# A change to a kernel

A Trainium2 kernel in raw Bass. Each change is traced through the code before it is run; then its result is given, and at the end why.

## The inputs

From the reference program:

~~~python
D_MODEL = 1024
BATCH = 1
SEQ = 256
DEPTH = 2
N_HEADS = 16
HEAD_DIM = D_MODEL // N_HEADS
N_MIXERS = 2
GRID_W = 64
NA_ROWS = 8
NA_COLS = 16
DIL_GROUPS = ((128, 1), (512, 4), (2048, 16))
N_GROUPS = len(DIL_GROUPS)
BAND_BLOCK = 128
D_FF = -(-8 * D_MODEL // (3 * 256)) * 256
RMS_EPS = 1e-6
NEG_INF = -1e30
N_A_LAYERS = (DEPTH + 1) // 2
N_B_LAYERS = DEPTH // 2
DEPTH_2 = 1
CTX_LEN = 256
N_MOD = 6
ADA_SCALE = 0.5
LN_EPS = 1e-5
DN_ALPHA = (2 * DEPTH_2) ** 0.25
DN_BETA = (8 * DEPTH_2) ** -0.25
SSD_HEADS = 8
SSD_HEAD_DIM = 64
SSD_INNER = SSD_HEADS * SSD_HEAD_DIM
SSD_GROUPS = 2
SSD_STATE = 128
SSD_CONV = 3
SSD_CHUNK = 128
SSD_XBC = SSD_INNER + 2 * SSD_GROUPS * SSD_STATE
RWKV_HEADS = 4
RWKV_HEAD_DIM = 64
RWKV_WIDTH = RWKV_HEADS * RWKV_HEAD_DIM
RWKV_DECAY_LORA = 64
RWKV_ICLR_LORA = 64
RWKV_GATE_LORA = 128
RWKV_COLS = 3 * RWKV_WIDTH + 2 * RWKV_DECAY_LORA + 2 * RWKV_ICLR_LORA + RWKV_GATE_LORA
RWKV_LNX_EPS = 64e-5
GLA_HEADS = 4
GLA_KEY_DIM = 32
def setup_inputs(seed=0):
    out = dict(first_inputs(seed))
    for name, value in second_inputs(seed + 1).items():
        if name != "x":
            out[name + "_2"] = value
    return out
def setup_inputs(seed=0):
    import zlib
    import numpy as np
    out = dict(_drawn_inputs(seed))
    spreads = {}
    factors = {'ctx_2': 16.051,
     'c_ctx_2': 5.481,
     'ada_b_2': 2.754,
     'ssd_conv_b_2': 56.67,
     'ssd_dt_bias_2': 37.24,
     'ssd_a_log_2': 30.752,
     'ssd_d_2': 170.854,
     'ssd_norm_w_2': 45.488,
     'rwkv_mu_2': 3.347,
     'rwkv_w0_2': 11.426,
     'rwkv_w2_2': 58.982,
     'rwkv_a0_2': 8.0,
     'rwkv_a2_2': 7.732,
     'rwkv_kk_2': 200.0,
     'rwkv_ka_2': 6.956,
     'rwkv_rk_2': 5.953,
     'rwkv_lnx_w_2': 200.0,
     'rwkv_lnx_b_2': 200.0,
     'gla_gu_2': 17.46,
     'gla_gb_2': 24.003,
     'gla_norm_w_2': 200.0,
     'ln2_b_2': 2.804}
    for name, (base, spread) in spreads.items():
        noise = np.random.default_rng([zlib.crc32(name.encode()), seed]).standard_normal(out[name].shape)
        drawn = base * np.exp(spread * noise) if base else spread * noise
        out[name] = jnp.asarray(drawn.astype(out[name].dtype))
    for name, factor in factors.items():
        out[name] = (out[name] * factor).astype(out[name].dtype)
    return out
~~~

## The kernel

This version passes the check below. Parts that the changes do not touch are left out, as marked.

~~~python
from contextlib import ExitStack
import numpy as np
import concourse.bass as bass
from concourse import mybir
F32 = mybir.dt.float32
F32R = mybir.dt.float32r
I32 = mybir.dt.int32
BF16 = mybir.dt.bfloat16
ALU = mybir.AluOpType
ACT = mybir.ActivationFunctionType
X = mybir.AxisListType.X
P = 128
D = 1024
KC = D // P
SEQ = 256
CTX = 256
NT = SEQ // P
ALL = CTX + SEQ
DEPTH = 2
HEADS = 16
HD = 64
# ... lines 22 to 25 left out
GROUPS = 3
# ... lines 27 to 32 left out
SLOTS = 6
# ... lines 34 to 54 left out
VCOL, VCOL_N = offsets([("conv_w", 24), ("conv_b", 8), ("mu", 36), ("rwkv_a0", 4), ("rwkv_kk", 2), ("rwkv_ka", 2),
                        ("rwkv_rk", 2), ("one_less_ka", 2)])
VROW, VROW_N = offsets([("rwkv_w0", 512), ("dt_bias", 16), ("a_log", 16), ("ssd_d", 8), ("ssd_norm_w", 512),
# ... lines 58 to 61 left out
        for part in range(2):
# ... lines 63 to 100 left out
SECOND_USE = {
# ... lines 102 to 105 left out
    "na_scaled": ("dil_max", 0), "dil_max": ("dil_max", 16), "na_biased": ("dil_biased", 0), "dil_biased": ("dil_biased", 16), "sh_down": ("dil_scores", 16),
    "ranked": ("dil_exp", 32), "placed": ("dil_turned", 32), "places_turned": ("dil_biased", 48),
    "spare_n": ("dil_pT", 32), "spare_end": ("dil_pv", 16), "spare_of": ("dil_o", 16), "spares": ("dil_max", 48),
    "spare_rows": ("gl_sums", 2), "mx_up": ("gl_lev", 14), "mx_hid": ("gl_q_n", 14), "mx_silu": ("gl_k_n", 14),
    "mx_y": ("gl_S_n", 6), "sh_added": ("gl_sc", 16), "x_final": ("mod_T", 8), "y_taken4": ("mod_rows0", 256), "y_taken5": ("mod_rows1", 256), "y1": ("gl_acc_n", 16),
    "hid_turned": ("gl_pv", 2), "hid_T": ("gl_decay", 6), "one_hot": ("gl_adds", 2), "row8_at": ("gl_kt", 2), "x_gathered": ("gl_kdec", 2), "xg": ("sd_xde_n", 6), "stored": ("x_in", 16), "sh_up_in": ("na_bias_in", 96), "sh_down_in": ("gain_b", 64), "up_in0": ("consts", 48),
    "up_in1": ("mod_in", 128), "down_in0": ("rk_tri", 32), "down_in1": ("stage_in", 64), "y_out0": ("router_in", 16), "y_out1": ("slot_loaded0", 384),
    "x_saved": ("gl_la", 1), "slot_toks": ("gl_ln", 1), "slot_at": ("gl_z", 1),
    "rk_z": ("sd_h_n", 6), "rk_za": ("sd_adds", 6),
    "y_filled": ("mod_silu", 1), "rk_tanh": ("gl_na", 1), "rk_v": ("sd_e", 1),
    "y_taken0": ("spare_up_in", 1024), "y_taken1": ("spare_down_in", 512)}
def constants():
    p = np.arange(P)[:, None]
    i = np.arange(P)[None, :]
    f = {}
    f["ident"] = (p == i)
# ... lines 122 to 128 left out
    for d in range(2):
        inc = (p <= i) if d == 0 else (p >= i)
        f[f"cum{d}"] = inc
        f[f"rest{d}"] = ~inc
        mid = (p % 64 <= 31) if d == 0 else (p % 64 >= 32)
        exc = (p < i) if d == 0 else (p > i)
        f[f"rk_inc{d}"] = (same & inc).astype(int) - (same & mid)
        f[f"rk_exc{d}"] = (same & exc).astype(int) - (same & mid)
        f[f"rk_tail{d}"] = (p // 64 == col) & ~mid
# ... lines 138 to 166 left out
    for d in range(2):
        inc = (p <= i) if d == 0 else (p >= i)
# ... lines 169 to 195 left out
def program(nc, d, out, names):
    ctx = ExitStack()
    sems = {}
    def S(name):
        name = SECOND_USE.get(name, (name, 0))[0]
        if name not in sems:
            sems[name] = ctx.enter_context(nc.semaphore(name))
        return sems[name]
# ... lines 204 to 208 left out
    psum = ctx.enter_context(nc.psum_tensor("psum", [P, 8, 512], F32))
# ... lines 210 to 229 left out
    def bank(b, n=512, off=0):
        return psum[:, b, off:off + n]
# ... lines 232 to 235 left out
    cst = alloc(sum(n for _, n in names.values()))
# ... lines 237 to 240 left out
    ident = C("ident")
# ... lines 242 to 269 left out
    hid_hi_f, hid_hi = both("hid_hi", hid_at, 2, 2 * SEQ)
# ... lines 271 to 277 left out
    def cols(w, n0, n=256):
        return w.rearrange("(p c) n -> p c n", p=P)[:, :, n0:n0 + n]
    def slot(n, c, w):
        return ring[:, n % SLOTS, 0:c * w].rearrange("p (c w) -> p c w", c=c)
    sp_items, pe_items = [0], [0]
    def load(sp, src, c, w):
        n = sp_items[0]
        sp_items[0] += 1
        if n >= SLOTS:
            sp.wait_ge(S("item_used"), n - SLOTS + 1)
        sp.dma_start(slot(n, c, w), src).then_inc(S(f"slot_loaded{n % SLOTS}"), 16)
    def take(pe, c, w):
        n = pe_items[0]
        pe_items[0] += 1
        pe.wait_ge(S(f"slot_loaded{n % SLOTS}"), 16 * (n // SLOTS + 1))
# ... lines 293 to 305 left out
    def hi_act(act, n, i=None):
        load_no = 16 * (n // SLOTS + 1)
        act.wait_ge(S(f"slot_loaded{n % SLOTS}"), load_no if i is None else 16 * i + load_no)
        used = n - HI + 1
        if used > 0:
            act.wait_ge(S("item_used"), used if i is None else 6 * i + used)
        act.activation(w_hi[n % HI][:, 0, :], ring[:, n % SLOTS, :], ACT.Copy).then_inc(S("w_hi"), 1)
# ... lines 313 to 326 left out
    def ctx_root_act(act):
        act.wait_ge(S("norm_var"), 1)
        act.activation(stat[:, 1, 0:NT], stat[:, 0, 0:2 * NT].rearrange("p (t s) -> p t s", s=2)[:, :, 1],
                       ACT.Sqrt, bias=ln_eps, scale=1.0).then_inc(S("norm_root"), 1)
    def ctx_rows_dve(dve):
        dve.wait_ge(S("stage_in"), 16 * 3)
# ... lines 333 to 375 left out
    def x_out(eng, c):
        eng.wait_ge(S("norm_turned"), 4 * 5 + c // 2 + 1)
        scale, shift, o = modT[:, 1, 0, c:c + 1], modT[:, 0, 0, c:c + 1], uT[:, c, CTX:ALL]
# ... lines 379 to 401 left out
    def rms_hi_act(act, gain, first, turned=False):
        k = norm_n["act"]
        norm_n["act"] += 1
        for q in range(4):
            act.wait_ge(S("norm_turned"), 4 * k + q + 1)
            for c in (2 * q, 2 * q + 1):
# ... lines 408 to 410 left out
                act.activation(o, i, ACT.Copy, scale=gain[:, c:c + 1]).then_inc(S("norm_T"), 1)
# ... lines 412 to 427 left out
    def rms_turn_pe(pe, first, between=None):
        k = norm_n["pe"]
        norm_n["pe"] += 1
        if k > RMS_NORMS:
            pe.wait_ge(S("norm_T"), KC * k)
        for t in range(NT):
            if t and between:
                between()
            pe.wait_ge(S("norm_rows"), NT * k + t + 1)
            rows = xn[:, t, :].rearrange("p (i c) -> p c i", c=KC)
            for q in range(4):
                for c in (2 * q, 2 * q + 1):
                    ins = pe.transpose(turned_bank(first, c)[:, t * P:(t + 1) * P], rows[:, c, :], ident)
                if t == NT - 1:
                    ins.then_inc(S("norm_turned"), 1)
    def fill_pe(pe, out, lhs, rhs, n):
        for _ in range(n):
            pe.matmul(out, lhs, rhs, start=True, stop=True, skip_group_check=True)
    def fill_x_pe(pe, b, n):
        fill_pe(pe, bank(b), x_hi[:, 0, 0:P], x_hi[:, 0:2, :].rearrange("p c s -> p (c s)"), n)
# ... lines 448 to 454 left out
    def rows_product(pe, key, parts):
        for i in range(D // 256):
            w = take_split(pe, KC, 256)
            for t in range(NT):
# ... lines 459 to 465 left out
                if i == D // 256 - 1:
                    ins.then_inc(S(("rows_first", "item_used")[t]), 1)
            if i < D // 256 - 1:
                ins.then_inc(S("item_used"), 1)
    res_n = {"act": 0, "dve": 0}
    def residual_act(act, item_count):
# ... lines 472 to 474 left out
        for t in range(NT):
            if t == 0:
                act.wait_ge(*at("rows_first", k + 1))
            else:
                act.wait_ge(S("item_used"), item_count)
# ... lines 480 to 492 left out
    def experts_sp(sp, n, up, down):
# ... lines 494 to 500 left out
        with sp.Fori(1, (n - 1) // 2) as i:
            for j in range(2):
                srcs = list(up(2 * i + 1 + j)) + [down(2 * i + j)]
                for m, w in enumerate(srcs):
                    q = n0 + 3 * j + m
                    sp.wait_ge(S("item_used"), 6 * i + (q - SLOTS + 1))
                    c, wd = (KC, 256) if m < 2 else (2, D)
                    sp.dma_start(slot(q, c, wd), w).then_inc(S(f"slot_loaded{q % SLOTS}"), 16)
        sp_items[0] = n0 + 6 * ((n - 1) // 2)
        load(sp, down(n - 1), 2, D)
    EX_BASE = {"ff0": 0, "ff1": N_FF}
    def experts_pe(pe, tag, n, late=None):
# ... lines 513 to 518 left out
        def up(e, m, i, static):
            for k in range(2):
# ... lines 521 to 529 left out
                ins.then_inc(S("item_used"), 1)
        def down(e, m, i, parity, first, last):
# ... lines 532 to 541 left out
            ins.then_inc(S("item_used"), 1)
# ... lines 543 to 555 left out
    def experts_act(act, tag, n, base, late=None):
# ... lines 557 to 559 left out
        def silu(e, used, first):
            act.wait_ge(S("item_used"), used)
# ... lines 562 to 579 left out
    def experts_dve(dve, tag, n, base, beside=None, late=None):
# ... lines 581 to 584 left out
        def one(e, used, parity):
            dve.wait_ge(S("ex_silu"), e + (eb + 1))
            done = 2 * e + cb
            dve.wait_ge(S("item_used"), used)
            dve.tensor_tensor(gate_act, gate_act, bank(1), ALU.mult).then_inc(S("ex_chain"), 1)
            dve.wait_ge(S("ex_chain"), done + 1)
            dve.tensor_copy(hid_hi[:, parity, :], gate_act).then_inc(S("ex_chain"), 1)
# ... lines 592 to 626 left out
    dil_qk = [[alloc(GROUPS, 2, SEQ) for _ in range(2)] for _ in range(2)]
# ... lines 628 to 651 left out
    PAIRS2 = HEADS
# ... lines 653 to 657 left out
    def na_pe(pe):
        def product(m, half, w):
            o = bank(6 + m % 2, SEQ, half * SEQ)
            hs = slice(half * P, (half + 1) * P)
            for c in range(KC):
                if m + half == 0:
                    x_part(pe, "na", c)
                if NA_ITEMS[m][1] < 2:
                    lhs, rhs = [a[:, c, hs] for a in w], (x_hi[:, c, :], x_lo[:, c, :])
                else:
                    lhs, rhs = (x_hi[:, c, hs], x_lo[:, c, hs]), [a[:, c, :] for a in w]
# ... lines 669 to 691 left out
        def values(j):
            pe.wait_ge(*at("na_pT", 2 * j + 2))
            moved(pe, NA_AT[j // 2, 2])
            if j:
                pe.wait_ge(*at("na_o", j))
            for t in range(NT):
                for kc in range(2):
                    for x in range(2):
                        h = 2 * j + x
                        ins = pe.matmul(bank(5, P, t * P)[HD * x:HD * x + HD, :], v_tok[:, kc, h * HD:(h + 1) * HD],
                                        na_pT[:, (2 * j + t) % PT_RING, 2 * x + kc, :], start=kc == 0, stop=kc == 1)
            ins.then_inc(S("na_pv"), 1)
        for s in NA_SLOTS:
            m, half = divmod(s, 2)
            if m < len(NA_ITEMS):
# ... lines 707 to 711 left out
                if half == 1:
                    ins.then_inc(S("item_used"), 1)
# ... lines 714 to 721 left out
    def na_move(eng, m):
        hb, kind = NA_ITEMS[m]
        eng.wait_ge(S("item_used"), NA_QKV + m + 1)
# ... lines 725 to 728 left out
    def na_act(act):
# ... lines 730 to 743 left out
        for s in NA_SLOTS:
            m, half = divmod(s, 2)
            if half == 1 and m < len(NA_ITEMS) and m % 2 == 0:
                dst, src, f = na_move(act, m)
                act.activation(dst, src, ACT.Copy, scale=f).then_inc(S("qkv_moved0"), 1)
# ... lines 749 to 757 left out
            if half == 1 and m < len(NA_ITEMS):
# ... lines 759 to 761 left out
                elif m == 5:
                    act.wait_ge(S("na_bias_in"), 16 * 5)
                    act.dma_start(cst[:, P:], d["cst"][:, P:]).then_inc(S("na_bias_in"), 16)
# ... lines 765 to 818 left out
    def dil_item(hb, g, kind):
        return DIL_AT[hb, g, kind]
    def dil_pe(pe):
        def product(n, half, w):
# ... lines 823 to 836 left out
            for c in range(KC):
                if n + half == 0:
                    x_part(pe, "dil", c)
                if kind < 2:
                    lhs, rhs = [a[:, c, hs] for a in w], (x_hi[:, c, :], x_lo[:, c, :])
                else:
                    lhs, rhs = (x_hi[:, c, hs], x_lo[:, c, hs]), [a[:, c, :] for a in w]
# ... lines 844 to 864 left out
        def turn(q, x, read):
            u = 2 * q + x
            if u == 0:
                fill_x_pe(pe, 5, 6)
# ... lines 869 to 873 left out
            for j in range(3):
                ins = pe.transpose(bank(4 + x, P, j * P), dil_p[:, x, j * P:(j + 1) * P], ident)
            ins.then_inc(S("dil_turned"), 1)
        def values(q, turns):
            hb, hp, t = heads2(q)
            pe.wait_ge(*at("dil_pT", turns))
            if q:
                pe.wait_ge(*at("dil_o", q))
            moved(pe, 12 + dil_item(hb, GROUPS - 1, 2))
            v = dil_v[hb % 2]
            for j in range(4):
                for x in range(2):
                    e = slice(2 * HD * hp + HD * x, 2 * HD * hp + HD * x + HD)
                    if j < 2:
                        cols_, lhs = slice(0, P), v[:, 0, j, e]
                        rhs = dil_pT[:, q % DIL_RING, x, j * P:(j + 1) * P]
                    else:
                        cols_, lhs = slice(HD * (j - 2), HD * (j - 1)), v[:, j - 1, t, e]
                        rhs = dil_pT[:, q % DIL_RING, x, SEQ + HD * (j - 2):SEQ + HD * (j - 1)]
# ... lines 893 to 898 stand in the diff
                if half == 0:
                    w = take_split(pe, KC, 256)
                    pe.wait_ge(S(f"qkv_moved{n % 2}"), (12 + n) // 2)
                ins = product(n, half, w)
                if half == 1:
                    ins.then_inc(S("item_used"), 1)
            for q in range(PAIRS2):
                if s == VALUES[q]:
                    values(q, sum(s > a + 3 for a in START) + sum(s > a + 4 for a in START))
            for q in range(PAIRS2):
# ... lines 909 to 914 left out
    def dil_move(eng, n):
        hb, g, kind = DIL_ITEMS[n]
        m = 12 + n
        eng.wait_ge(S("item_used"), DIL_QKV + n + 1)
# ... lines 919 to 968 left out
    def dil_dve(dve):
# ... lines 970 to 987 left out
        dve.wait_ge(S("stage_in"), 16 * 2)
# ... lines 989 to 1003 left out
    def o_split_act(act, done, counts, item):
        for k, cs in enumerate((slice(0, 6), slice(6, 8))):
            act.wait_ge(*at(done, counts[k]))
            act.wait_ge(S("item_used"), item)
# ... lines 1008 to 1020 left out
    def block1_sp(sp):
        sp.wait_ge(S("x_in"), 16)
        W = d["na_w_qkv"][0]
        for hb, kind in NA_ITEMS:
            load(sp, cols(W, 256 * (4 * kind + hb)), KC, 256)
        for i in range(4):
            load(sp, d["na_w_o"][0].rearrange("(c p) n -> p c n", p=P)[:, :, 256 * i:256 * i + 256], KC, 256)
        ffn_sp(sp, 0)
        W = d["dil_w_qkv"][0]
        for n, (hb, g, kind) in enumerate(DIL_ITEMS):
            load(sp, cols(W, 256 * (12 * g + 4 * kind + hb)), KC, 256)
            if 6 <= n < 6 + FILLS:
                fill_sp(sp, n - 6)
        for i in range(4):
            load(sp, d["dil_w_o"][0].rearrange("(c p) n -> p c n", p=P)[:, :, 256 * i:256 * i + 256], KC, 256)
# ... lines 1036 to 1047 left out
    def block1_pe(pe):
        pe.wait_ge(S("consts"), 16 * 3)
        rms_turn_pe(pe, 6)
# ... lines 1051 to 1066 stand in the diff
        act.dma_start(x_tok, d["x"][0].rearrange("(t p) c -> p t c", p=P)).then_inc(S("x_in"), 16)
        for k, n in enumerate(("norm_mix_pre", "norm_ffn_pre")):
            act.dma_start(gains[:, 2 * k:2 * k + 2, :], d[n].rearrange("l (p c) -> p l c", p=P)).then_inc(S("consts"), 16)
        act.dma_start(ident, d["cst"][:, 0:P]).then_inc(S("consts"), 16)
# ... lines 1071 to 1092 left out
        for t in range(NT):
            src = d["neg_dist"][:, t * DIL_W:(t + 1) * DIL_W]
            act.dma_start(neg_dist[t], src).then_inc(S("stage_in"), 16)
# ... lines 1096 to 1106 left out
        act.wait_ge(S("mod_in"), 16 * 8)
# ... lines 1108 to 1149 left out
    TILES = ALL // P
    KAPPA = float(np.exp(np.float32(-0.5)))
    top[0] = base_top
    vcol = alloc(VCOL_N)
    vrow = alloc(VROW_N)
# ... lines 1155 to 1161 left out
    gdT = alloc(ALL)
# ... lines 1163 to 1180 left out
    def mod_inputs(act):
        act.dma_start(c_in[:, 0, :], d["c_2"][0].rearrange("(p c) -> p c", p=P)).then_inc(S("mod_in"), 16)
        act.dma_start(c_in[:, 1, :], d["c_ctx_2"].rearrange("(p c) -> p c", p=P)).then_inc(S("mod_in"), 16)
        act.dma_start(ada_cols, d["ada_b_2"][0].rearrange("(j p c) -> p j c", j=6, p=P)).then_inc(S("mod_in"), 16)
    def mod1_act(act):
        act.wait_ge(S("mod_in"), 16 * 3)
        act.activation(silu_c.rearrange("p k v -> p v k"), c_in, ACT.Silu).then_inc(S("mod_silu"), 1)
    def block2_loads(act):
        act.dma_start(ctx_tok, d["ctx_2"][0].rearrange("(t p) c -> p t c", p=P)).then_inc(S("stage_in"), 16)
        act.dma_start(lev_masks.rearrange("p a b -> p (a b)"), d["lev_masks"]).then_inc(S("rk_tri"), 16)
        act.dma_start(vcol, d["vcol"]).then_inc(S("mod_in"), 16)
        act.dma_start(vrow, d["vrow"].to_broadcast([P, VROW_N])).then_inc(S("mod_in"), 16)
        act.dma_start(mats.rearrange("p a b -> p (a b)"), d["mats"]).then_inc(S("mod_in"), 16)
        for g, dst in ((2, g1_b), (5, g2_b)):
            act.dma_start(dst, d["ada_b_2"][:, g * D:(g + 1) * D].to_broadcast([P, D])).then_inc(S("mod_in"), 16)
# ... lines 1196 to 1260 left out
    def mod2_pe(pe):
# ... lines 1262 to 1266 left out
        for n, (j, half) in enumerate(MOD2_COLS):
            pe.wait_ge(*at("mod2_rows", n + 1))
            for c in range(4):
                ins = pe.transpose(bank(SUM_BANK[n], P, c * P), mod_acc[j][:, 4 * half + c::KC], ident)
            ins.then_inc(S("mod_sums"), 1)
    def mod2_dve(dve):
        dve.wait_ge(S("mod_in"), 16 * 8)
# ... lines 1274 to 1287 left out
    uT = alloc(KC, ALL)
    ctx_tok = mem[:, mod_at + 6 * D:mod_at + 6 * D + NT * D].rearrange("p (t c) -> p t c", t=NT)
# ... lines 1290 to 1296 stand in the diff
    RW_ORDER = [6, 7, 2, 3, 0, 1, 4, 5, 8]
# ... lines 1298 to 1304 stand in the diff
    def mix_jobs():
        for n, (c0, w, kind) in enumerate(mix_items):
            if kind == "tok_x":
                dst = z_tok[:, :, c0:c0 + 256] if c0 < XBC0 else og_tok
# ... lines 1309 to 1311 left out
            elif kind == "tok_all":
                for k in range(2):
                    yield n, k, 2, gv_tok[:, 2 * k:2 * k + 2, :], 1.0
            else:
                for k in range(max(1, w // P)):
# ... lines 1317 to 1330 stand in the diff
            sp.dma_start(ring[:, q, 0:KC * w].rearrange("p (c w) -> p c w", c=KC), cols(d["w_in_2"][0], c0, w)
                         ).then_inc(S(f"slot_loaded{q}"), 16)
    MIX_JOBS = list(mix_jobs())
    J_OG, J_DT, J_XBC, J_RW = 5, 6, 7, 17
    def mix_moved(eng, m):
        eng.wait_ge(S(f"mix_moved{m % 2}"), m // 2 + 1)
    def mix_half_pe(pe, m, part):
        n, k, parts, dst, f = MIX_JOBS[m]
        c0, width, kind = mix_items[n]
        b = 6 + m % 2
# ... lines 1341 to 1349 stand in the diff
            for c in range(4 * part, 4 * part + 4):
# ... lines 1351 to 1357 stand in the diff
                    ins = pe.matmul(bank(b, width, a * width), uT[:, c, tiles[a] * P:(tiles[a] + 1) * P], w[:, c, :],
                                    start=c == 0, stop=c == KC - 1)
        if part == 1:
            ins.then_inc(S("item_used") if k == parts - 1 else S("mix_half"), 1)
    def mix_move(eng, m):
        n, k, parts, dst, f = MIX_JOBS[m]
        if k == parts - 1:
            eng.wait_ge(S("item_used"), MIX + n + 1)
# ... lines 1366 to 1374 left out
        if m % 2 == 0:
            ins = nc.scalar.activation(dst, src, ACT.Copy, scale=f)
        else:
            ins = nc.vector.tensor_scalar(dst, src, f, None, ALU.mult)
        ins.then_inc(S(f"mix_moved{m % 2}"), 1)
# ... lines 1380 to 1389 left out
    def silu_act(act):
# ... lines 1391 to 1400 left out
        act.activation(stat[:, 1, 0:8], stat[:, 0, 0:8], ACT.Sqrt, scale=1 / 64, bias=ln_eps).then_inc(S("group_root"), 1)
    def shift_act(act, k):
# ... lines 1403 to 1405 left out
        for s in range(2):
            act.activation(rwT[:, j, s * 256:s * 256 + 256], rw_in[:, j, s * 256:s * 256 + 256], ACT.Copy,
                           scale=shift_c[:, s, j:j + 1]).then_inc(S("shift_mid"), 1)
# ... lines 1409 to 1466 left out
        def ymm(t, lo, n, lhs, rhs, last=False):
# ... lines 1468 to 1478 left out
        for dr in range(2):
# ... lines 1480 to 1546 left out
    def gla_act(act):
# ... lines 1548 to 1553 left out
        for dr in range(2):
# ... lines 1555 to 1557 left out
            act.activation(gl_rest, bank(1), ACT.Exp, scale=1 / 16).then_inc(S("gl_decay"), 1)
            act.activation(gl_cum, bank(2, 256), ACT.Exp, scale=1 / 16).then_inc(S("gl_decay"), 1)
            act.activation(gl_tot, bank(2, TILES, 256), ACT.Exp, scale=1 / 16).then_inc(S("gl_decay"), 1)
# ... lines 1561 to 1577 left out
    def gla_dve(dve):
# ... lines 1579 to 1589 left out
        for dr in range(2):
# ... lines 1591 to 1610 left out
            if dr == 0:
                dve.wait_ge(S("rk_tri"), 16)
# ... lines 1613 to 1650 left out
        for dr in range(2):
# ... lines 1652 to 1765 left out
    loga = alloc(TILES, 16)
# ... lines 1767 to 1776 left out
    def ssd_pre_pe(pe, n):
        if n < 3:
            return
# ... lines 1780 to 1788 stand in the diff
            pe.wait_ge(S("conv_silu"), 2)
        if t >= 2:
            pe.wait_ge(S("sd_turn_out"), 2 * (t - 1))
        for j in range(4):
            pe.transpose(bank(2 * (t % 2), P, j * P), xbcT[:, j, t * P:(t + 1) * P], ident)
        for j in range(2):
            ins = pe.transpose(bank(2 * (t % 2) + 1, P, j * P), xbcT[:, 4 + j, t * P:(t + 1) * P], ident)
        ins.then_inc(S("sd_turn"), 1)
    def ssd_pre_act(act, n):
        if n == 0:
            act.activation(vr("a_log"), vr("a_log"), ACT.Exp).then_inc(S("sd_a"), 1)
            act.wait_ge(S("sd_na"), 1)
            act.activation(sp_t[:, 1, :], sp_t[:, 0, :], ACT.Exp).then_inc(S("sd_e"), 1)
# ... lines 1802 to 1804 left out
        elif n == 3:
            act.wait_ge(S("sd_sums"), 1)
            act.activation(esums.rearrange("p a b c d -> p (a b c d)"), bank(4, 192), ACT.Exp).then_inc(S("sd_esums"), 1)
# ... lines 1808 to 1813 left out
    def ssd_pre_dve(dve, n):
# ... lines 1815 to 1823 left out
        elif n == 2:
# ... lines 1825 to 1833 left out
            dve.tensor_scalar(flat2(loga), flat2(loga), -1.0, None, ALU.mult).then_inc(S("sd_loga"), 1)
# ... lines 1835 to 1849 left out
        dr, t = SD[m]
# ... lines 1851 to 1861 left out
        dr, t = SD[m]
# ... lines 1863 to 1871 left out
        dr, t = SD[m]
# ... lines 1873 to 1881 left out
        for dr in range(2):
# ... lines 1883 to 1893 left out
    def ssd_skip_act(act):
        act.dma_start(tri.rearrange("p a b -> p (a b)"), d["tri_masks"]).then_inc(S("stage_in"), 16)
        act.wait_ge(S("sd_turn_out"), 8)
        for t in range(NT):
            for h in range(8):
                ins = act.activation(y_mix[:, t, 64 * h:64 * h + 64], xs_tok[:, 2 + t, 64 * h:64 * h + 64], ACT.Copy,
                                     scale=vr("ssd_d")[:, h:h + 1])
        ins.then_inc(S("sd_skip"), 1)
    def ssd_state_act(act):
        for dr in range(2):
            act.wait_ge(S("sd_adds"), dr + 1)
            act.activation(sd_h[:, dr, 0, :], bank(3 + dr), ACT.Copy).then_inc(S("sd_h_n"), 1)
    def ssd_xdt_act(act, m):
        dr, t = SD[m]
        if m >= 2:
            act.wait_ge(S("sd_diag"), m - 1)
        for h in range(8):
            ins = act.activation(sd_xdt[:, m % 2, 64 * h:64 * h + 64], xs_tok[:, 2 + t, 64 * h:64 * h + 64], ACT.Copy,
                                 scale=dtv[:, 2 + t, dr * 8 + h:dr * 8 + h + 1])
        ins.then_inc(S("sd_xdt_n"), 1)
    def ssd_decay_act(act, m):
        act.wait_ge(S("sd_seg"), m + 1)
        link(act, "act", act.activation(sd_L[:, m % 2], sd_L[:, m % 2], ACT.Relu, scale=-1.0))
        act.activation(sd_L[:, m % 2], sd_L[:, m % 2], ACT.Exp, scale=-1.0).then_inc(S("sd_L"), 1)
    def ssd_xde_dve(dve, k):
        for dr in range(2):
# ... lines 1920 to 1926 left out
    def ssd_sc_dve(dve):
        dve.wait_ge(S("stage_in"), 16 * 4)
        dve.wait_ge(S("sd_scores"), 1)
        for dr in range(2):
# ... lines 1931 to 1937 left out
        for dr in range(2):
# ... lines 1939 to 1945 left out
        dr, t = SD[m]
# ... lines 1947 to 1952 left out
        dr, t = SD[m]
# ... lines 1954 to 1986 left out
    dcol = alloc(2, 2, TILES, 4)
# ... lines 1988 to 2016 left out
    lw = [flat(a).rearrange("p (t n) -> p t n", t=TILES) for a in ab]
# ... lines 2018 to 2026 left out
    def steps(dr):
        g = list(range(8)) if dr == 0 else [3, 2, 1, 0, 7, 6, 5, 4]
# ... lines 2029 to 2036 left out
        for dr in range(2):
# ... lines 2038 to 2041 left out
    def rwkv_prep_pe(pe):
        def za(dr):
            for p2 in range(2):
                ins = pe.matmul(bank(6 + p2), mats[half(dr), 1, p2 * P:(p2 + 1) * P], rk[half(dr), 7, :],
                                start=True, stop=True)
            ins.then_inc(S("rk_za"), 1)
        def sums(dr, kind, b):
            for p2 in range(2):
                for t in range(TILES):
# ... lines 2051 to 2056 stand in the diff
        za(0)
        pe.wait_ge(S("rk_sq"), 1)
        for t in range(TILES):
            for p2 in range(2):
                ins = pe.matmul(bank(4, 2, 4 * t + 2 * p2), sq[:, p2, t * P:(t + 1) * P], C("head_cols"), start=True, stop=True)
# ... lines 2062 to 2065 left out
        sums(0, "exc", 0)
        sums(0, "inc", 2)
        pe.wait_ge(S("rk_norm"), 1)
        shifted(pe, 5)
        for t in range(TILES):
            for j in range(2):
                ins = pe.transpose(bank(4 + t // 2, P, (t % 2) * 256 + j * P), rk[:, 4 + j, t * P:(t + 1) * P], ident)
# ... lines 2073 to 2075 left out
        for p2 in range(2):
            for t in range(TILES):
                for x in range(2):
                    j = 4 * t + 2 * p2 + x
                    ins = pe.matmul(bank(6 + p2, P, t * P)[half(x), :], head_inv[:, j:j + 1].to_broadcast([P, HD]), ident, start=True, stop=True)
# ... lines 2081 to 2094 stand in the diff
        for t in range(NT):
            ins = pe.matmul(bank(1, 256, t * 256), rk[:, 8, CTX + t * P:CTX + (t + 1) * P], mats[:, 2, :], start=True,
                            stop=True)
        ins.then_inc(S("rk_gate"), 1)
        pe.wait_ge(S("rk_E"), 4)
        for dr in range(2):
            pe.wait_ge(S("rk_bk"), dr + 1)
            for n, (rows, b) in enumerate(((bT, 6), (kd, 4))):
                if dr:
                    pe.wait_ge(S("rk_turned"), n + 1)
                for t in range(TILES):
                    for j in range(2):
                        ins = pe.transpose(bank(b + t // 2, P, (t % 2) * 256 + j * P), rows[dr][:, j, t * P:(t + 1) * P],
                                           ident)
                ins.then_inc(S("rk_turn"), 1)
    def rwkv_prep_act(act):
        shift_act(act, 8)
        for dr in range(2):
            act.wait_ge(S("rk_zb"), dr + 1)
            act.activation(lw[dr], lw[dr], ACT.Sigmoid).then_inc(S("rk_lw"), 1)
        for dr in range(2):
            act.wait_ge(*at("rk_za", dr + 1))
            for p2 in range(2):
                ins = act.activation(aTt[dr][:, p2, :], bank(6 + p2), ACT.Sigmoid,
                                     bias=vc("rwkv_a0")[:, 2 * dr + p2:2 * dr + p2 + 1])
# ... lines 2120 to 2129 left out
        act.activation(head_inv, bank(4, 16), ACT.Sqrt).then_inc(S("rk_norm"), 1)
        act.wait_ge(S("group_sums"), 2)
        act.activation(stat[:, 1, 0:4], stat[:, 0, 0:4], ACT.Sqrt, scale=1 / 256, bias=ln_eps).then_inc(S("group_root"), 1)
# ... lines 2133 to 2149 stand in the diff
            for n, (dst, b) in enumerate(((btok, 6), (ktok, 4))):
                act.wait_ge(S("rk_turn"), 2 * dr + n + 1)
                act.activation(dst[dr], psum[:, b:b + 2, :].rearrange("p b (t c) -> p (b t) c", t=2), ACT.Copy
                               ).then_inc(S("rk_turned"), 1)
    def rwkv_keys_dve(dve):
        for p2 in range(2):
            link(dve, "dve", dve.tensor_scalar(kkT[:, p2, :], rk[:, 2 + p2, :], vc("rwkv_kk")[:, p2:p2 + 1], None, ALU.mult))
        dve.tensor_tensor(sq, kkT, kkT, ALU.mult).then_inc(S("rk_sq"), 1)
    def rwkv_prep_dve(dve):
        link(dve, "dve", dve.tensor_scalar(vc("one_less_ka"), vc("rwkv_ka"), -1.0, 1.0, ALU.mult, ALU.add))
        for dr in range(2):
            dve.wait_ge(*at("rk_z", dr + 1))
            dve.tensor_tensor(lw[dr], psum[:, 2 * dr:2 * dr + 2, :].rearrange("p b (t c) -> p (b t) c", t=2),
# ... lines 2163 to 2165 left out
        for p2 in range(2):
            link(dve, "dve", dve.tensor_scalar(kd[0][:, p2, :], aTt[0][:, p2, :], vc("rwkv_ka")[:, p2:p2 + 1],
                                               vc("one_less_ka")[:, p2:p2 + 1], ALU.mult, ALU.add))
# ... lines 2169 to 2177 left out
        for dr in range(2):
            link(dve, "dve", dve.tensor_tensor(bT[dr], kkT, aTt[dr], ALU.mult))
            dve.wait_ge(S("rk_E"), 3 + 2 * dr)
# ... lines 2181 to 2183 left out
        dve.wait_ge(S("rk_E"), 7)
        for dr in range(2):
            dve.tensor_tensor(khT[dr], khT[dr], kkT, ALU.mult)
            dve.tensor_tensor(rhT[dr], rhT[dr], rk[:, 0:2, CTX:ALL], ALU.mult).then_inc(S("rk_kr"), 1)
        for dr in range(2):
# ... lines 2189 to 2192 left out
        for p2 in range(2):
# ... lines 2194 to 2196 left out
        dve.wait_ge(S("rk_tri"), 32)
# ... lines 2198 to 2200 left out
        for p2 in range(2):
# ... lines 2202 to 2205 left out
    def rwkv_a_pe(pe):
        pe.wait_ge(S("rk_turned"), 4)
        for m, (dr, kind, tp) in enumerate(RK_UNITS):
# ... lines 2209 to 2212 left out
            for tile in range(2):
                t = 2 * tp + tile
                for a in range(2):
                    for c in range(2):
                        for x in range(2):
                            lhs = (bT if kind in ("b", "rb") else kd)[dr][half(x), a, chunk(t, c)]
                            rhs = (khT[dr][half(x), a, chunk(t, c)] if kind in ("b", "k")
                                   else rhT[dr][half(x), a, chunk(t - 2, c)])
                            ins = pe.matmul(psum[half(c), 4 * (m % 2) + x, tile * P + a * HD:tile * P + a * HD + HD],
                                            lhs, rhs, start=True, stop=True)
# ... lines 2223 to 2226 left out
    def rwkv_av_pe(pe, m):
        dr, kind, tp = RK_UNITS[m]
# ... lines 2229 to 2232 left out
        for tile in range(2):
            for h in range(4):
                for c in range(2):
                    lhs, rhs = akm[j % 2][half(c), tile, h, :], v_t[half(c), 2 * tp + tile, HD * h:HD * h + HD]
# ... lines 2237 to 2252 left out
        for m, (dr, kind, tp) in enumerate(RK_UNITS):
# ... lines 2254 to 2272 left out
    def rwkv_levels_pe(pe):
        def x(n, u):
            dr, tiles = unit(u)
# ... lines 2276 to 2291 left out
        def double(n, u):
            dr, tiles = unit(u)
# ... lines 2294 to 2316 left out
    def rwkv_levels_pool(pool):
        pool.wait_ge(S("rk_tri"), 32)
        pool.wait_ge(S("rk_A"), 6)
        for n in range(LEVELS):
            for u in range(4):
                dr, tiles = unit(u)
# ... lines 2323 to 2340 left out
    def rwkv_levels_dve(dve):
        for u in range(4):
            dr, tiles = unit(u)
# ... lines 2344 to 2349 left out
        for n in range(1, LEVELS):
            for u in range(4):
                dr, tiles = unit(u)
# ... lines 2353 to 2418 left out
        for dr in range(2):
# ... lines 2420 to 2444 left out
        for dr in range(2):
# ... lines 2446 to 2449 left out
    def rwkv_end_act(act):
        act.wait_ge(S("group_sums"), 3)
        act.activation(stat[:, 1, 0:8], stat[:, 2, 0:8], ACT.Sqrt, scale=1 / 64, bias=lnx_eps).then_inc(S("group_root"), 1)
# ... lines 2453 to 2499 left out
    def out_w_act(act, i, h):
        n, at_h = W_OUT + i, slice(1024 * h, 1024 * h + 1024)
        item_loaded(act, n)
        act.activation(out_hi[i][:, 0, at_h], ring[:, n % SLOTS, at_h], ACT.Copy).then_inc(S("w_hi"), 1)
# ... lines 2504 to 2545 left out
    def wo_pe(pe):
# ... lines 2547 to 2560 left out
        for i in range(4):
            wo_part(pe, i, 1, (3,), False, True).then_inc(S("item_used"), 1)
    def wo_act(act):
        out_turned_act(act, 3, 1)
        ln_load(act, 0)
        act.dma_start(router_w, d["router_w_2"][0].rearrange("(p c) e -> p c e", p=P)).then_inc(S("router_in"), 16)
# ... lines 2567 to 2666 left out
    ROUTER_BANK = 3
# ... lines 2668 to 2670 left out
    def out_ln_dve(dve, g_b):
        def added(t):
            if t == 0:
                dve.wait_ge(*at("rows_first", 5))
            else:
                dve.wait_ge(S("item_used"), MOE)
# ... lines 2677 to 2730 left out
    def router_pe(pe):
        pe.wait_ge(*at("router_in", 16))
        for t in range(NT):
# ... lines 2734 to 2739 stand in the diff
    def router_act(act):
        act.wait_ge(*at("routed", 1))
# ... lines 2742 to 2898 left out
        kind, n = PAIRS[k]
# ... lines 2900 to 2902 left out
    def moe_sp(sp):
        sp.wait_ge(*at("item_used", MOE))
# ... lines 2905 to 2914 left out
        for k, (kind, n) in enumerate(PAIRS + [("end", 0)]):
# ... lines 2916 to 2960 left out
        for k, (kind, n) in enumerate(PAIRS):
# ... lines 2962 to 3073 left out
    def xg_act(act, b, u):
        act.wait_ge(*at("x_gathered", 4 * b + u + 1))
        after(act, "mx_up", 2 * b - 2)
        for i in range(2):
            c = 2 * u + i
            act.activation(xg[:, b % 2, c, :], bank((3, 2)[u % 2], 256, 256 * i), ACT.Identity,
                           scale=modT[:, 4, 0, c:c + 1], bias=modT[:, 3, 0, c:c + 1]).then_inc(S("xg"), 1)
    def y_out(act, k):
        kind, n = PAIRS[k]
# ... lines 3083 to 3183 left out
    def block2_sp(sp):
        mix_in_sp(sp)
        sp.wait_ge(S("sd_diag"), 4)
        for i in range(4):
            q = ITEM_SLOT[W_OUT + i]
            sp.dma_start(ring[:, q, :].rearrange("p (c w) -> p c w", c=KC),
                         d["w_out_2"][0].rearrange("(c p) n -> p c n", p=P)[:, :, 256 * i:256 * i + 256]
                         ).then_inc(S(f"slot_loaded{q}"), 16)
        moe_sp(sp)
# ... lines 3193 to 3199 stand in the diff
        rwkv_prep_pe(pe)
        rwkv_a_pe(pe)
        rwkv_levels_pe(pe)
# ... lines 3203 to 3210 stand in the diff
        shared_down_pe(pe)
        moe_pe(pe)
# ... lines 3213 to 3259 left out
    with ctx:
        block = ctx.enter_context(nc.Block())
        @block.sync
        def _(sp):
# ... lines 3264 to 3271 left out
        def _(pe):
# ... lines 3273 to 3275 left out
        def _(act):
# ... lines 3277 to 3279 left out
        def _(dve):
# ... lines 3281 to 3283 left out
        def _(pool):
# ... lines 3285 to 3287 left out
dil_w_qkv dil_w_o ffn_w_gate ffn_w_up ffn_w_down c_2 ctx_2 c_ctx_2 ada_w_2 ada_b_2 w_in_2 w_out_2
ln1_w_2 ln1_b_2 ln2_w_2 ln2_b_2 router_w_2 exp_w1_2 exp_w3_2 exp_w2_2 sh_w1_2 sh_w3_2 sh_w2_2""".split()
def packed(v):
# ... lines 3291 to 3293 left out
    cols_ = {"conv_w": col("ssd_conv_w"), "conv_b": col("ssd_conv_b"), "mu": col("rwkv_mu"), "rwkv_a0": col("rwkv_a0"),
             "rwkv_kk": col("rwkv_kk"), "rwkv_ka": col("rwkv_ka"),
             "rwkv_rk": v["rwkv_rk_2"][0].reshape(2, P).T, "one_less_ka": np.zeros((P, 2), np.float32)}
    rows_ = {"rwkv_w0": "rwkv_w0", "dt_bias": "ssd_dt_bias", "a_log": "ssd_a_log", "ssd_d": "ssd_d",
             "ssd_norm_w": "ssd_norm_w", "lnx_w": "rwkv_lnx_w", "lnx_b": "rwkv_lnx_b", "gla_gb": "gla_gb",
             "gla_norm_w": "gla_norm_w", "router_b": "router_b"}
    rows_ = {k: v[n + "_2"][0].reshape(1, -1) for k, n in rows_.items()}
# ... lines 3301 to 3309 left out
    for table, parts in ((VCOL, cols_), (VROW, rows_)):
        off = 0
# ... lines 3312 to 3318 stand in the diff
    import concourse.bacc as _bacc
    from concourse import mybir as _mybir
# ... lines 3321 to 3325 left out
    for name, a in [(n, given[n]) for n in _INS] + list(packed(given).items()) + list(consts.items()):
# ... lines 3327 to 3333 left out
~~~

## The check

Each version is built for the chip and then run in the instruction-level simulator with its race detector on. The run must end, and the outputs must be finite and agree with the reference within bounds. A version can fail by a data race, a semaphore race, a deadlock, NaN or inf, wrong values, a read of memory that it has not written, or a refusal by the build. The simulator fills memory that was never written with NaN and refuses most reads of bytes that still belong to an earlier tile.

## Change 1, to the kernel above

~~~diff
--- before.py
+++ after.py
@@ -893,6 +893,9 @@
                     ins = pe.matmul(psum[HD * x:HD * x + HD, 5, DIL_W + cols_.start:DIL_W + cols_.stop], lhs, rhs,
                                     start=j == 0, stop=j >= 2, skip_group_check=True)
             ins.then_inc(S("dil_pv"), 1)
+            if q >= PAIRS2 - 4:
+                fill_pe(pe, bank(6 + (12 + dil_item(3, GROUPS - 1, 2)) % 2, SEQ), dil_qk[0][0][:, 0, 0, 0:P],
+                        dil_qk[0][0][:, 0, 0, :], 1)
         for s in SLOTS2:
             n, half = divmod(s, 2)
             if n < len(DIL_ITEMS):
@@ -1051,16 +1054,16 @@
         na_pe(pe)
         fill_pe(pe, bank(6), kT[:, 0, 0:P], kT[:, 0:2, :].rearrange("p c s -> p (c s)"), 3)
         rows_product(pe, "wo0", (0, 6))
-        fill_x_pe(pe, 0, 12)
+        fill_x_pe(pe, 0, 20)
         rms_turn_pe(pe, 0)
         experts_pe(pe, "ff0", N_FF, mod_pe)
         pe.wait_ge(*at("mod_done", MOD_DONE))
-        fill_x_pe(pe, 0, 12)
+        fill_x_pe(pe, 0, 25)
         rms_turn_pe(pe, 6)
         dil_pe(pe)
         fill_pe(pe, bank(0), dil_qk[0][0][:, 0, 0, 0:P], dil_qk[0][0][:, 0, :, :].rearrange("p c s -> p (c s)"), 3)
         rows_product(pe, "wo1", (0, 6))
-        fill_x_pe(pe, 0, 12)
+        fill_x_pe(pe, 0, 20)
         rms_turn_pe(pe, 0)
         experts_pe(pe, "ff1", N_FF, mod2_pe)
     def block1_act(act):
@@ -1290,7 +1293,7 @@
     MIX = MOD
     Z0, XBC0, DT0, RW0, GQ0, GV0, GD0, OG0 = 0, 512, 1536, 1552, 2704, 2960, 3216, 3248
     rw_in = alloc(9, ALL)
-    mix_items = ([(GD0, 32, "chan"), (GQ0, 256, "chan"), (GV0, 256, "tok_all"), (OG0, 256, "tok_x"), (DT0, 16, "dt")]
+    mix_items = ([(GD0, 48, "chan"), (GQ0, 256, "chan"), (GV0, 256, "tok_all"), (OG0, 256, "tok_x"), (DT0, 16, "dt")]
                  + [(XBC0 + 256 * i, 256, "chan") for i in range(4)]
                  + [(Z0 + 256 * i, 256, "tok_x") for i in range(2)]
                  + [(RW0 + 256 * i, 256, "chan") for i in (3, 1, 0, 2)] + [(RW0 + 1024, 128, "chan")])
@@ -1298,7 +1301,8 @@
     W_OUT = MIX + len(mix_items)
     RW_ITEM = W_OUT - 5
     assert MIX % SLOTS == 2 and W_OUT % SLOTS == 0
-    ITEM_SLOT = [n % SLOTS for n in range(RW_ITEM)] + [4, 5, 4, 5, 4] + [0, 1, 2, 3]
+    DT_ITEM = MIX + 4
+    ITEM_SLOT = [n % SLOTS if n != DT_ITEM else None for n in range(RW_ITEM)] + [4, 5, 4, 5, 4] + [0, 1, 2, 3]
     def item_loaded(eng, n):
         q = ITEM_SLOT[n]
         eng.wait_ge(S(f"slot_loaded{q}"), 16 * ITEM_SLOT[:n + 1].count(q))
@@ -1317,14 +1321,19 @@
                     if c0 == GQ0:
                         yield n, k, 2, gqkT[:, k, :], 32 ** -0.5 if k == 0 else 1.0
                     elif c0 == GD0:
-                        yield n, 0, 1, gdT[0:32, :], 1.0
+                        yield n, 0, 1, gdT[0:48, :], 1.0
                     elif c0 >= RW0:
                         yield n, k, w // P, rw_in[:, (c0 - RW0) // P + k, :], 1.0
                     else:
                         yield n, k, 2, xbcT[:, (c0 - XBC0) // P + k, :], 1.0
     def mix_in_sp(sp):
-        for c0, w, _ in mix_items[:-5]:
-            load(sp, cols(d["w_in_2"][0], c0, w), KC, w)
+        for c0, w, kind in mix_items[:-5]:
+            if kind == "dt":
+                sp_items[0] += 1
+            elif c0 == GD0:
+                load(sp, cols(d["gd_dt_w"], 0, w), KC, w)
+            else:
+                load(sp, cols(d["w_in_2"][0], c0, w), KC, w)
         for n, (c0, w, _) in enumerate(mix_items[-5:]):
             q = ITEM_SLOT[RW_ITEM + n]
             sp.wait_ge(S("item_used"), RW_ITEM - 2 + n if n < 2 else RW_ITEM + n - 1)
@@ -1341,9 +1350,17 @@
         if part == 0:
             if k == 0:
                 pe_items[0] += 1
-                item_loaded(pe, MIX + n)
+                if kind != "dt":
+                    item_loaded(pe, MIX + n)
             if m >= 2:
                 mix_moved(pe, m - 2)
+        if kind == "dt":
+            mix_moved(pe, 0)
+            for t in (2 * part, 2 * part + 1):
+                ins = pe.transpose(bank(b, width, t * width), gdT[32:48, t * P:(t + 1) * P], ident[32:48, 32:48])
+            if part == 1:
+                ins.then_inc(S("item_used"), 1)
+            return
         w = ring[:, ITEM_SLOT[MIX + n], 0:KC * width].rearrange("p (c w) -> p c w", c=KC)
         if kind == "chan":
             wd = min(P, width)
@@ -1351,7 +1368,7 @@
                 ins = pe.matmul(psum[0:wd, b, 0:ALL], w[:, c, k * P:k * P + wd], uT[:, c, :], start=c == 0,
                                 stop=c == KC - 1)
         else:
-            tiles = {"tok_x": (2, 3), "tok_all": (2 * k, 2 * k + 1), "dt": range(TILES)}[kind]
+            tiles = {"tok_x": (2, 3), "tok_all": (2 * k, 2 * k + 1)}[kind]
             per = len(tiles) // 2
             for a in range(per * part, per * part + per):
                 for c in range(KC):
@@ -1780,9 +1797,8 @@
         pe.wait_ge(S("sd_loga"), 1)
         for dr in range(2):
             for n, lhs in enumerate((C(f"cum{dr}"), C(f"rest{dr}"), C("ones"))):
-                for t in range(TILES):
-                    ins = pe.matmul(bank(4, 8, ((dr * 3 + n) * TILES + t) * 8), lhs, loga[:, t, dr * 8:dr * 8 + 8],
-                                    start=True, stop=True)
+                ins = pe.matmul(bank(4, TILES * 8, (dr * 3 + n) * TILES * 8).rearrange("p (t e) -> p t e", t=TILES), lhs,
+                                loga[:, :, dr * 8:dr * 8 + 8], start=True, stop=True)
         ins.then_inc(S("sd_sums"), 1)
     def ssd_turn_pe(pe, t):
         if t == 0:
@@ -2051,6 +2067,7 @@
                     ins = pe.matmul(bank(b + p2, P, t * P), lw[dr][:, t, p2 * P:(p2 + 1) * P], C(f"rk_{kind}{dr}"),
                                     start=True, stop=True)
             ins.then_inc(S("rk_c"), 1)
+        fill_pe(pe, bank(4, SEQ), ident, cst[:, 0:SEQ], 3)
         shifted(pe, 7)
         for n in (len(MIX_JOBS) - 2, len(MIX_JOBS) - 1):
             mix_moved(pe, n)
@@ -2081,14 +2098,6 @@
         ins.then_inc(S("rk_ss"), 1)
         pe.wait_ge(S("rk_vt"), 1)
         sums(1, "exc", 4)
-        pe.wait_ge(S("rk_E"), 1)
-        for dr in range(2):
-            lead = names[f"rk_tail{dr}"][0]
-            for p2 in range(2):
-                for t in range(TILES):
-                    ins = pe.matmul(bank(0, 4, ((dr * 2 + p2) * TILES + t) * 4), lw[dr][:, t, p2 * P:(p2 + 1) * P],
-                                    cst[:, lead:lead + 4], start=True, stop=True)
-        ins.then_inc(S("rk_c"), 1)
         pe.wait_ge(S("rk_E"), 3)
         sums(1, "inc", 2)
         pe.wait_ge(S("rk_sig"), 1)
@@ -2133,17 +2142,25 @@
         act.wait_ge(*at("rk_v", 1))
         act.activation(v_t, psum[:, 4:6, :].rearrange("p b (t c) -> p (b t) c", t=2), ACT.Copy).then_inc(S("rk_vt"), 1)
         act.dma_start(rk_mask.rearrange("p d n i -> p (d n i)"), d["rk_masks"]).then_inc(S("rk_tri"), 16)
+        def ends(dr, kind, b):
+            at_end = 63 if (kind == "inc") == (dr == 0) else 0
+            k0 = 0 if kind == "inc" else 2
+            return act.activation(dcol[:, dr, :, :, k0:k0 + 2],
+                                  psum[:, b:b + 2, at_end::64].rearrange("p a (t c) -> p a t c", c=2), ACT.Exp,
+                                  scale=-KAPPA if kind == "inc" else KAPPA)
         act.wait_ge(S("rk_c"), 2)
         act.activation(khT[0], psum[:, 0:2, :], ACT.Exp, scale=-KAPPA).then_inc(S("rk_E"), 1)
         act.activation(rhT[0], psum[:, 2:4, CTX:ALL], ACT.Exp, scale=-KAPPA).then_inc(S("rk_E"), 1)
+        ends(0, "exc", 0)
+        ends(0, "inc", 2)
         act.activation(ex[0], psum[:, 2:4, :], ACT.Exp, scale=KAPPA).then_inc(S("rk_E"), 1)
         act.wait_ge(S("rk_c"), 3)
+        ends(1, "exc", 4)
         act.activation(khT[1], psum[:, 4:6, :], ACT.Exp, scale=-KAPPA).then_inc(S("rk_E"), 1)
-        act.wait_ge(S("rk_c"), 5)
+        act.wait_ge(S("rk_c"), 4)
         act.activation(ex[1], psum[:, 2:4, :], ACT.Exp, scale=KAPPA).then_inc(S("rk_E"), 1)
         act.activation(rhT[1], psum[:, 2:4, CTX:ALL], ACT.Exp, scale=-KAPPA).then_inc(S("rk_E"), 1)
-        act.activation(dcol.rearrange("p d a b c -> p (d a b c)"), bank(0, 64), ACT.Exp, scale=-KAPPA
-                       ).then_inc(S("rk_E"), 1)
+        ends(1, "inc", 2).then_inc(S("rk_E"), 1)
         act.wait_ge(S("rk_gate"), 1)
         act.activation(rk_g, bank(1).rearrange("p (t c) -> p t c", t=NT), ACT.Copy).then_inc(S("rk_vt"), 1)
         for dr in range(2):
@@ -2734,6 +2751,8 @@
             for c in range(KC):
                 if t == 0:
                     pe.wait_ge(S("norm_T"), KC * 6 + c + 1)
+                if c == KC // 2:
+                    fill_pe(pe, bank(0, SEQ), ident, cst[:, 0:SEQ], 1)
                 ins = pe.matmul(bank(3, EXPERTS, t * EXPERTS), aT[:, c, t * P:(t + 1) * P], router_w[:, c, :],
                                 start=c == 0, stop=c == KC - 1)
         ins.then_inc(S("routed"), 1)
@@ -3193,7 +3212,7 @@
     def block2_pe(pe):
         ctx_turn_pe(pe)
         pe.wait_ge(S("x_added"), NT * 3 + 1)
-        fill_pe(pe, bank(4), hid_hi[:, 0, 0:P], hid_hi[:, 0, :], 12)
+        fill_pe(pe, bank(4), hid_hi[:, 0, 0:P], hid_hi[:, 0, :], 23)
         rms_turn_pe(pe, 0)
         pe.wait_ge(S("norm_T"), KC * 6)
         mixed_pe(pe)
@@ -3203,8 +3222,8 @@
         rwkv_scan_pe(pe)
         wo_pe(pe)
         fill_y = bank(0, SEQ, SEQ), ident, cst[:, 0:SEQ]
-        fill_pe(pe, *fill_y, 7)
-        rms_turn_pe(pe, ROUTER_BANK, lambda: fill_pe(pe, *fill_y, 5))
+        fill_pe(pe, *fill_y, 12)
+        rms_turn_pe(pe, ROUTER_BANK, lambda: fill_pe(pe, *fill_y, 8))
         router_pe(pe)
         shared_pe(pe)
         rank_pe(pe)
@@ -3312,7 +3331,9 @@
         for k, a in parts.items():
             assert table[k] == (off, a.shape[1]), (k, off, a.shape)
             off += a.shape[1]
-    return {"vcol": np.concatenate(list(cols_.values()), 1), "vrow": np.concatenate(list(rows_.values()), 1),
+    w_in = v["w_in_2"][0]
+    return {"gd_dt_w": np.concatenate([w_in[:, 3216:3248], w_in[:, 1536:1552]], 1),
+            "vcol": np.concatenate(list(cols_.values()), 1), "vrow": np.concatenate(list(rows_.values()), 1),
             "mats": m.reshape(P, -1), "rpb_rows": v["na_rpb"].reshape(-1)[at].reshape(P, -1)}
 def kernel(**inputs):
     import numpy as _np
~~~

### Trace

1. Hunks in diff order.
   - `values` in `dil_pe`: for q = 12..15, one fill matmul into bank 6 or 7, reading `dil_qk[0][0]`.
   - `block1_pe`: fill counts 12→20, 12→25, 12→20, into bank 0.
   - `mix_items`: the GD0 item goes from 32 to 48 columns.
   - `ITEM_SLOT`: entry `DT_ITEM` becomes None. This touches ring slots and the `slot_loaded` counts.
   - `mix_jobs`: dst becomes `gdT[0:48, :]`.
   - `mix_in_sp`: the dt load is dropped and the GD0 source is `gd_dt_w`.
   - `mix_half_pe`: the dt product becomes transposes of `gdT[32:48]`.
   - `ssd_pre_pe`: four matmuls merge into one in bank 4.
   - `rwkv_prep_pe`: a fill into bank 4 is added; the `rk_tail` block (bank 0, one `rk_c`) is removed.
   - `rwkv_prep_act`: `ends` writes `dcol` from banks 0-5, and the `rk_c` wait goes 5→4.
   - `router_pe`: a fill into bank 0. `block2_pe`: fill counts 12→23, 7→12, 5→8.
   - `packed`: new array `gd_dt_w`.

2. Dil fill. q = 12..15 belong to head block 3 (16 values over 4 blocks). `values` calls `moved(pe, 12 + dil_item(hb, GROUPS - 1, 2))` with hb = 3, so exactly the item that names the fill bank has been moved out. A later item in the same bank would matter only if (3, 2, 2) is not the last of its parity; `DIL_ITEMS` is left out. The operand is the one read by the existing `fill_pe(pe, bank(0), dil_qk[0][0]...)`, written for earlier head blocks whose products PE has long consumed. Nothing printed contradicts it.

3. Larger fill counts in `block1_pe` and `block2_pe`. They repeat the same output and operands between the same waits, so the accessed bytes and the semaphore counts do not change.

4. Mix item numbering. Block 1 loads 12 NA items, 4 wo, 33 for the first ffn, 36 dil, 4 wo, and 33 for the second. The 33 is D_FF / 256 = 11 experts times 3, matching `sp_items[0] = n0 + 6 * ((n - 1) // 2)` plus the first two and the last one. The sum is 122, and 122 % 6 = 2 agrees with `assert MIX % SLOTS == 2`. There are 5 + 4 + 2 + 5 = 16 mix items, so W_OUT = 138 and 138 % 6 = 0. RW_ITEM = 133 and DT_ITEM = 126, whose slot was 0.

5. Ring reuse with the gap. Item 127 waits `item_used >= 122` as before. Item 132 goes to slot 0 and waits 127, while the previous slot 0 user is now item 120. `item_used` is still raised for dt through `if part == 1: ins.then_inc(S("item_used"), 1)`. `item_loaded` recounts: for item 132, `ITEM_SLOT[:133].count(0)` is 22 (23 multiples of 6 minus item 126), and the actual loads are 22. For item 138 the count is 23. These waits adapt correctly.

6. Does anything else count `slot_loaded0` by a constant? `SECOND_USE` holds `"y_out1": ("slot_loaded0", 384)`. `S` maps `y_out1` onto that semaphore, and `at` supplies the offset. Its use elsewhere fits: `"y_out0": ("router_in", 16)` follows the single router load of 16.
   - Before the change, slot 0 loads were items 0, 6, ..., 132, which is 23, plus item 138, which is 24. 24 × 16 = 384, exactly the offset.
   - After the change, item 126 issues no DMA (`if kind == "dt": sp_items[0] += 1`). The total is 23 × 16 = 368.
   - The table line is not in the diff, so the offset stays 384.

7. Consequence for `y_out1`. A wait for its first completion asks for 384 + 16 = 400. After one y store the semaphore holds 368 + 16 = 384; only the second store would bring it to 400. A wait that guards reuse of the parity 1 staging buffer stands before that second store is issued. A closing wait for all N stores asks for 384 + 16N while the maximum is 368 + 16N. Either is short by 16. The wait lines in `y_out` and the MoE tail are left out, but a second-use entry with an exact base exists for offset waits. The lost 16 is supplied by nobody else: `mix_in_sp`'s last five use slots 4 and 5, and `block2_sp` uses `ITEM_SLOT[W_OUT + i]` = 0..3 once each.

8. The other semaphore reuses. `mix_moved`, `mix_half` and `item_used` keep their counts: dt is one job, J_DT = 6. `rk_c` falls from 5 to 4, and no printed `SECOND_USE` entry names it as a base. `rk_E` still totals 7: khT[0], rhT[0], ex[0], khT[1], ex[1], rhT[1], and the last `ends`.

9. dt transposes. The input is 16 partitions by 128 columns starting at partition 32, with the identity block on the same partitions; the output is 128 by 16 per tile at `t * width`. `mix_moved(pe, 0)` covers the job 0 write of `gdT[0:48]`. Weight columns 3216:3248 then 1536:1552 match GD0 and DT0, so rows 32..47 are dt. `mix_move`'s source lines are left out. `packed(given).items()` supplies the new input.

10. `ssd_pre_pe`: column offset (dr*3+n)*32 + t*8 + e equals the old ((dr*3+n)*4+t)*8 + e, and rhs is 4 × 8 columns. Equivalent.

11. `ends`. For dr = 0, inc at column 63 of a chunk gives all − mid = ~mid, the old tail. Exc at column 0 gives −mid, and scale +KAPPA makes exp(−KAPPA·mid). For dr = 1 the ends swap, and `at_end` yields 0 for inc and 63 for exc. `at_end::64` over 512 columns gives 8 = t by c. Is bank 0 or 2 overwritten before those reads? PE waits `rk_E >= 3` before `sums(1, "inc", 2)`; the `ends(0, ...)` calls precede the third increment on ScalarE, whose queue is strict FIFO by the Trainium skill's PSUM page. Bank 4 is similarly read before khT[1]'s increment. The removed `rk_E >= 1` wait guarded only the removed bank 0 writes.

12. Remaining fills. The bank 4 fill in `rwkv_prep_pe` follows earlier phases whose closing waits are partly left out; undecided from print. The router fill writes bank 0 while accumulation goes on in bank 3, a different bank, so that group's `has_written` bits are untouched by the Trainium skill's zero-region rule on its PSUM page.

13. Weighing. The rewritten arithmetic holds. The skipped slot 0 load leaves `slot_loaded0` at 368 under an alias that assumes 384. This is independent of schedule: a `y_out1` wait near the end never gets its last 16. The possible races of steps 2 and 12 are only unproven. The forecast is a run that stops on a semaphore in the MoE output stage.

Verdict before the run: it deadlocks (chance of passing: 5 in 100).

### Result

The version failed with a data race.

~~~text
PsumBankConflict: PSUM bank conflict (core 0): PE WRITE(psum) and the earlier Activation READ(psum) both use PSUM bank 0, partitions 0-31, and nothing orders them: the earlier instruction is Activation instruction #677 and engine PE is only synchronized with Activation instructions through #676.
Prior Instruction I-12489 : ACT Activation wait:S[norm_turned]>=27 out=[dt.float32@mem_49_set+19376:[[53200, 128], [1, 256]]] in=[dt.float32@psum_set:[[4096, 128], [1, 256]], dt.float32@mem_49_set+25229:[[53200, 128], [1, 1]], dt.float32@mem_49_set+25245:[[53200, 128], [1, 1]], 0] func=ActivationFunctionType.Identity  update:S[norm_T]++1
Current Instruction I-8754 :  PE Matmult wait:S[norm_T]>=53 out=[dt.float32@psum_set:[[4096, 128], [1, 256]]] in=[dt.float32@mem_49_set+12288:[[53200, 128], [1, 256]], dt.float32@mem_49_set+12288:[[53200, 128], [1, 128]]] start_tensor_calc=True stop_tensor_calc=True tile_size=(128, 128) tile_position=(0, 0) 
~~~

## Trying a fix

The message names PE's write of bank 0 behind `norm_T` >= 53, and Activation #677, a read of bank 0 behind `norm_turned` >= 27. In `router_pe` 53 is `KC * 6 + c + 1` at c = 4, where the new fill stands. 27 is 4·6 + 2 + 1, the third pair, c = 4 and 5; chunk 4 makes count 53, so #677 is likely chunk 5, count 54. Turned chunks likely take banks (3 + c) % 8, which puts chunk 5 in bank 0. Step 12 looked only at bank 3. The fill needs count 54; placing it at c = 5 keeps its bank. Separately, steps 6 and 7 hold: the dropped dt load leaves `slot_loaded0` at 23·16 = 368, so the base of `y_out1` must follow.

~~~diff
--- before.py
+++ after.py
@@ -110,5 +110,5 @@
     "mx_y": ("gl_S_n", 6), "sh_added": ("gl_sc", 16), "x_final": ("mod_T", 8), "y_taken4": ("mod_rows0", 256), "y_taken5": ("mod_rows1", 256), "y1": ("gl_acc_n", 16),
     "hid_turned": ("gl_pv", 2), "hid_T": ("gl_decay", 6), "one_hot": ("gl_adds", 2), "row8_at": ("gl_kt", 2), "x_gathered": ("gl_kdec", 2), "xg": ("sd_xde_n", 6), "stored": ("x_in", 16), "sh_up_in": ("na_bias_in", 96), "sh_down_in": ("gain_b", 64), "up_in0": ("consts", 48),
-    "up_in1": ("mod_in", 128), "down_in0": ("rk_tri", 32), "down_in1": ("stage_in", 64), "y_out0": ("router_in", 16), "y_out1": ("slot_loaded0", 384),
+    "up_in1": ("mod_in", 128), "down_in0": ("rk_tri", 32), "down_in1": ("stage_in", 64), "y_out0": ("router_in", 16), "y_out1": ("slot_loaded0", 368),
     "x_saved": ("gl_la", 1), "slot_toks": ("gl_ln", 1), "slot_at": ("gl_z", 1),
     "rk_z": ("sd_h_n", 6), "rk_za": ("sd_adds", 6),
@@ -2752,5 +2752,5 @@
                 if t == 0:
                     pe.wait_ge(S("norm_T"), KC * 6 + c + 1)
-                if c == KC // 2:
+                if c == KC // 2 + 1:
                     fill_pe(pe, bank(0, SEQ), ident, cst[:, 0:SEQ], 1)
                 ins = pe.matmul(bank(3, EXPERTS, t * EXPERTS), aT[:, c, t * P:(t + 1) * P], router_w[:, c, :],
~~~

At c = 5 the fill stands behind `norm_T` >= 54, the count that chunk 5's read of bank 0 raises, so the write follows the read; in the second token tile all eight counts are already in. The base 368 matches 22 ring loads before `W_OUT` plus one after. The remaining risk is a left-out reader of bank 0, or a left-out base tied to the reduced `rk_c` count. Both seem less likely than a pass. Chance of passing: 84 in 100.

The patched version passed the check.

The run bears out both hunks together: no bank conflict and no stop on `y_out1`. It tested neither hunk alone, and the patched version was not run on a chip. The move cures the race: the fill stays in bank 0, one chunk later, behind the count it needs. The bank map rests on the left-out `turned_bank`, and that activation #677 raises count 54 is read from the message, since its lines are left out. By that map, a fill left at c = 4 could use an earlier chunk's free bank instead.

## Why change 1 failed

The rule that decides the race is on the Trainium skill's PSUM page: two engines on one bank and quadrant need an order between them. Before the change PE's only writes in this loop went to bank 3, behind the wait for chunk 0.

A chip could be harmed, depending on timing, through `PSUM_COLLISION` or through c = 5 being read after the fill's start=True matmul replaced it.

A semaphore used a second time, with no reset in between, needs a base equal to the count it has reached when that use begins.

The trace in hindsight. Step 12 stopped short at "The router fill writes bank 0 while accumulation goes on in bank 3, a different bank". That sentence is true, but the step tested only the `has_written` bits of PE's own group and never asked who still reads bank 0. `rms_turn_pe(pe, ROUTER_BANK, ...)` has just turned eight chunks of 256 columns. PE writes bank 3 after waiting for chunk 0 alone, which would race in the passing kernel if bank 3 held a second chunk. That points to one chunk per bank, all eight banks in use.

Steps 5 to 7 hold up in the count, and the patched version changes that offset. The hang itself was not run, and the `y_out1` wait lines are left out; the race in the router comes earlier. Step 13's forecast that the run stops on a semaphore was false: the races it called "only unproven" did not include the router fill's, which step 12 had let pass.

To carry over. When a matmul is added behind a wait, list which other engine may still read or write the target bank and quadrant at that count, not only whether PE is accumulating there. When a load is dropped, recount the offsets of semaphores used a second time.
